# A change to a kernel

A Trainium2 kernel in raw Bass. Each change is traced through the code before it is run; then its result is given, and at the end why.

## The inputs

From the reference program:

~~~python
D_MODEL = 1024
BATCH = 1
SEQ = 256
DEPTH = 2
HEAD_DIM = 64
BLOCK = 128
A_HEADS = 8
A_KV_HEADS = 2
WINDOW = 128
B_HEADS = 8
FOX_BIAS_INIT = 3.0
C_HEADS = 8
IDX_HEADS = 4
IDX_DIM = 64
DSA_TOPK_MAX = 256
D_HEADS = 8
MLA_Q_RANK = 256
MLA_KV_RANK = 128
MLA_NOPE = 64
MLA_ROPE = 32
MLA_V = 64
ROPE_THETA = 10000.0
N_EXPERTS = 16
N_GROUPS = 4
EXPERTS_PER_GROUP = N_EXPERTS // N_GROUPS
TOPK_GROUPS = 1
TOPK_EXPERTS = 2
D_FF_EXPERT = 512
LN_EPS = 1e-5
RMS_EPS = 1e-6
ALPHA = (2 * DEPTH) ** 0.25
BETA = (8 * DEPTH) ** -0.25
N_EVEN = (DEPTH + 1) // 2
N_ODD = DEPTH // 2
MIX_WIDTH = A_HEADS * HEAD_DIM + B_HEADS * HEAD_DIM
EVEN_SIZES = (A_HEADS * HEAD_DIM, A_KV_HEADS * HEAD_DIM, A_KV_HEADS * HEAD_DIM,
              B_HEADS * HEAD_DIM, B_HEADS * HEAD_DIM, B_HEADS * HEAD_DIM, B_HEADS)
EVEN_VALUE_SLOTS = (2, 5)
ODD_VALUE_SLOTS = (2,)
N_SUB = 3
HALF_STEP = 0.5
D_FF = 2816
CONV_WIDTH = 4
EPS = 1e-6
LRU_WIDTH = D_MODEL
LRU_HEADS = 8
LRU_C = 8.0
def setup_inputs(seed=0):
    out = dict(first_inputs(seed))
    for name, value in second_inputs(seed + 1).items():
        if name != "x":
            out[name + "_2"] = value
    return out
def setup_inputs(seed=0):
    import zlib
    import numpy as np
    out = dict(_drawn_inputs(seed))
    spreads = {}
    factors = {'even_b_f': 40.008,
     'even_sinks': 2.713,
     'odd_q_norm': 8.0,
     'odd_kv_norm': 8.0,
     'lru_ba_2': 8.0,
     'lru_bx_2': 8.0,
     'ssd_conv_b_2': 3.327,
     'ssd_d_2': 3.231,
     'mlstm_conv_b_2': 2.97,
     'mlstm_norm_g_2': 2.886,
     'mlstm_skip_2': 4.309}
    for name, (base, spread) in spreads.items():
        noise = np.random.default_rng([zlib.crc32(name.encode()), seed]).standard_normal(out[name].shape)
        drawn = base * np.exp(spread * noise) if base else spread * noise
        out[name] = jnp.asarray(drawn.astype(out[name].dtype))
    for name, factor in factors.items():
        out[name] = (out[name] * factor).astype(out[name].dtype)
    return out
~~~

## The kernel

This version passes the check below. Parts that the changes do not touch are left out, as marked.

~~~python
from contextlib import ExitStack
import numpy as np
import concourse.bass as bass
from concourse import mybir
ALU = mybir.AluOpType
ACT = mybir.ActivationFunctionType
F32 = mybir.dt.float32
F32R = mybir.dt.float32r
AX = mybir.AxisListType
P = 128
T = 256
TT = T // P
# ... lines 13 to 15 left out
MW = P + T
# ... lines 17 to 54 left out
EVEN_IN, ODD_IN, HYB_IN = 2312, 1380, 4624
PW = 768
PC = 256
EVEN_SPANS = [(0, 256), (256, 1024), (1024, 1792), (1792, 2304)]
HYB_SPANS = [(1024, 1792), (1792, 2560), (4096, 4624), (2560, 3328), (3328, 4096), (0, 768), (768, 1024)]
C_ID, C_NEGW, C_NEGC, C_CAUS, C_TRIT, C_BD, C_COS, C_SIN, C_TIE, NCONST = np.cumsum(
# ... lines 61 to 63 left out
class Stage:
    def __init__(self, name, kind, n, u, cb, ub, v2, me):
# ... lines 66 to 69 left out
        self.pieces, self.used, self.n_proj, self.before = [], [], 0, None
# ... lines 71 to 90 left out
def constants():
# ... lines 92 to 106 left out
    c[:, C_COS:C_COS + 32] = np.cos(ang).reshape(TT, P, 16).transpose(1, 0, 2).reshape(P, 32)
    c[:, C_SIN:C_SIN + 32] = np.sin(ang).reshape(TT, P, 16).transpose(1, 0, 2).reshape(P, 32)
# ... lines 109 to 135 left out
def make_plan(a):
    items, plan = [], []
    def project(r, w, spans=None):
# ... lines 139 to 143 left out
        r.n_proj = len(r.pieces)
# ... lines 145 to 150 left out
    for name in STAGES:
# ... lines 152 to 183 left out
        for p in range(len(r.pieces)):
# ... lines 185 to 187 left out
            used += -(-r.pieces[p][3] // P) if name in ("hyb", "mlstm") and p < r.n_proj else 1
# ... lines 189 to 197 left out
    for r, after in zip(work, work[1:]):
        after.before = r
    for r, after in zip(plan, plan[1:]):
        r.scaled_by_pool = r.kind in ("even", "moe", "odd") and after.kind in ("even", "moe", "odd")
    return items, plan, v2
def program(nc, a, out):
    items, plan, v2_end = make_plan(a)
    with ExitStack() as ctx:
        sems = {}
        def S(name):
            if name not in sems:
                sems[name] = ctx.enter_context(nc.semaphore(name))
            return sems[name]
# ... lines 211 to 217 left out
        CON = sb("CON", [P, NCONST])
# ... lines 219 to 234 left out
        WGH, WGL = (sb(n, [P, 2, 2 * KD * P], F32R) for n in ("WGH", "WGL"))
        XTB = sb("XTB", [P, 2, KD, T], F32R)
        XTH, XTL = XTB[:, 0, :, :], XTB[:, 1, :, :]
        with nc.sbuf_tensor("AR", [P, NAR], F32) as AR:
# ... lines 239 to 249 left out
        ID = CON[:, C_ID:C_ID + P]
# ... lines 251 to 265 left out
            def c(self, ins):
                self.n += 1
                ins.then_inc(S(self.name), 1)
                self.e.wait_ge(S(self.name), self.n)
        def bc(ap, shape):
            return ap.to_broadcast(shape)
# ... lines 272 to 274 left out
        LG = carve(A0 + 1024, 2, MW)
        PB = carve(A0 + 1024 + 2 * MW, 2, MW)
# ... lines 277 to 287 left out
        TMO = carve(0, TT, ODD_IN)
        WUQ = carve(TT * ODD_IN, 2, 768)
        DQ = carve(A1, TT, 8, 96)
        DKV = carve(A1 + 1536, TT, 8, 128)
        DK = carve(A1 + 3584, TT, 8, 96)
        SELM = carve(A1 + 5120, MW)
        SCR = carve(A1 + 5120 + MW, MW)
        TMPS = carve(A1 + 5120 + 2 * MW, MW)
        CQT = carve(A1 + 6272, 3, T)
        WUKV = carve(A1 + 6272 + 768, 1024)
        KZO = CQT[:, 0:2, :]
        CQN = DKV[:, :, 0:3, :]
        QIT = DQ.rearrange("p t h d -> p (t h d)")[:, 0:5 * T].rearrange("p (h t) -> p h t", t=T)
# ... lines 301 to 308 left out
        IOTA, EID, RANK, SLOTC, IOTA2, SLOTC2, FOLD = (
            MC[:, c0 - C_IOTA:c0 - C_IOTA + n] for c0, n in
# ... lines 311 to 367 left out
        def units_of(name):
# ... lines 369 to 377 left out
            else:
# ... lines 379 to 381 left out
                for h in range(8):
                    out_.append(Head(kind="dsa", h=h, scale=HD ** -0.5, at=HD * h, q=QK[:, (h // 2) % 2, 0:T],
                                     k=KZO[:, h % 2, :], v=TMO[:, :, 576:640]))
# ... lines 385 to 403 left out
        TILE_OF = {r.name: [(p, j) for p in range(r.n_proj) for j in range(-(-r.pieces[p][3] // P))]
# ... lines 405 to 538 left out
        def _(pool):
# ... lines 540 to 577 left out
            gmul(G4, G4, bc(by_row.unsqueeze(3), (P, 48, 4, 8)), ALU.mult).then_inc(S("fold"), 1)
            gmul(K4, K4, bc(WQKV[:, 0, :, :].unsqueeze(2), (P, 16, 4, 4)), ALU.mult).then_inc(S("fold"), 1)
# ... lines 580 to 592 left out
            for n, r in enumerate(plan):
# ... lines 594 to 646 left out
                if r.name == "mlstm":
# ... lines 648 to 650 left out
                    for h in range(4):
# ... lines 652 to 655 left out
                        for dst, w in zip(BDS[h], (0, 2)):
                            for j in range(4):
                                ins = nc.gpsimd.tensor_tensor(
                                    dst[:, j, :].rearrange("p (n o) -> p n o", o=4),
                                    bc(WQKV[:, w, 4 * h + j, :].unsqueeze(1), (P, 32, 4)),
                                    CON[:, C_BD:C_BD + 128].rearrange("p (n o) -> p n o", o=4), ALU.mult)
# ... lines 662 to 669 left out
        def _(pe):
# ... lines 671 to 689 left out
            def out_rows(r, half=0):
                for q in range(4):
                    out_piece(r, r.n_proj + 4 * half + q, 2 * q, r.sb + KD // 2 * (1 + half))
            def out_piece(r, p, k0, split):
# ... lines 694 to 698 left out
                for k, t in sorted(by_k, key=lambda x: x[1]) if last else by_k:
                    if last and k == 0 and t == 1:
                        ins.then_inc(S("y0"), 1)
                    for q, (x_, w_) in enumerate(((XTH, hi), (XTH, lo), (XTL, hi))):
                        for h in range(2):
                            ins = mm(PSY[:, t, 512 * h:512 * h + 512], x_[:, k0 + k, t * P:(t + 1) * P],
                                     w_[:, k, 512 * h:512 * h + 512], start=p == r.n_proj and k == 0 and q == 0,
                                     stop=last and k == 1 and q == 2, skip_group_check=True)
                ins.then_inc(S("w_used"), 1)
            def project(r, evac):
                for p in range(r.n_proj):
                    w, i, c0 = r.pieces[p][3], p // 3, PC * (p % 3)
# ... lines 711 to 716 left out
                    if c0 == 0 and i >= 2:
# ... lines 718 to 720 left out
                    for t in range(TT):
                        for k in range(KD):
                            if p == 0 and t == 0 and k % 2 == 0:
                                pe.wait_ge(S("x_low"), r.sb + k // 2 + 1)
                            for q, (x_, w_) in enumerate(((XTH, hi), (XTH, lo), (XTL, hi))):
                                ins = mm(PS[:, 4 * (i % 2) + 2 * t + c0 // 512, c0 % 512:c0 % 512 + w],
# ... lines 727 to 744 left out
            def attention(r, units):
                groups = GROUPS[r.name]
                first = {i: g for g, (_, i) in enumerate(groups)}
                def transposed(g):
# ... lines 749 to 752 left out
                    for t in range(TT):
# ... lines 754 to 763 left out
                        elif kind == "mla":
                            nc.tensor.transpose(q_[0:96, :], DQ[:, t, i, :], ID)
                            ins = nc.tensor.transpose(k_[0:96, :], DK[:, t, i, :], ID)
                        else:
                            h = i - 8
                            ins = nc.tensor.transpose(q_, TMO[:, t, HD * h:HD * h + P], ID)
                            if i == 8:
                                ins = nc.tensor.transpose(k_[0:HD, :], TMO[:, t, 512:576], ID)
                    ins.then_inc(S("qk_ps"), 1)
                def scores(i):
# ... lines 774 to 777 left out
                    for t, (c0, c1) in enumerate(BLK):
                        ins = mm(PS[:, 2 + b, c0:c1], w.q[:, t * P:(t + 1) * P], w.k[:, 0:c1 - c0],
                                 start=True, stop=True)
                    ins.then_inc(S("scores"), 1)
                def probs(i):
# ... lines 783 to 786 left out
                    for c in range(3):
                        ins = nc.tensor.transpose(PS[:, 4 + b, c * P:(c + 1) * P], PB[:, b, c * P:(c + 1) * P], ID)
# ... lines 789 to 829 left out
            def odd(r):
# ... lines 831 to 834 left out
                for h in range(5):
                    for t in range(TT):
                        ins = nc.tensor.transpose(PS[0:HD, h // 2, (h % 2) * T + t * P:(h % 2) * T + (t + 1) * P],
                                                  TMO[:, t, 640 + HD * h:640 + HD * (h + 1)], ID)
                ins.then_inc(S("odd_ps"), 1)
                pe.wait_ge(S("qit"), 3)
                for h in range(4):
                    for t, (c0, c1) in enumerate(BLK):
                        ins = mm(PS[:, 4 + h, c0:c1], QIT[0:HD, h, t * P:(t + 1) * P], QIT[0:HD, 4, 0:c1 - c0],
                                 start=True, stop=True)
                    ins.then_inc(S("dots"), 1)
                pe.wait_ge(S("odd_made"), 1)
# ... lines 847 to 852 left out
                pe.wait_ge(S("odd_made"), 2)
                for t in range(TT):
                    for c0, c1 in ((0, 512), (512, 768)):
                        for k in range(2):
                            ins = mm(PS[:, 4 + 2 * t + c0 // 512, 0:c1 - c0], CQT[:, k, t * P:(t + 1) * P],
                                     WUQ[:, k, c0:c1], start=k == 0, stop=k == 1)
# ... lines 859 to 864 left out
                pe.wait_ge(S("odd_made"), 3)
# ... lines 866 to 940 left out
            def moe(r):
# ... lines 942 to 1062 left out
                def marks(i):
# ... lines 1064 to 1071 left out
                    if i >= DENSE:
                        col_ = [bc(MKR[:, j, i - 1:i], (P, P)) for j in range(TT)]
# ... lines 1074 to 1172 left out
            def hyb(r):
# ... lines 1174 to 1212 left out
                def spread(h):
# ... lines 1214 to 1216 left out
                    one = bc(ID[:, h:h + 1], (P, P))
                    tri = CON[:, C_CAUS:C_CAUS + P]
# ... lines 1219 to 1238 left out
                def lru_out(q):
                    out_piece(r, r.n_proj + q, 2 * q, r.sb + KD // 2)
# ... lines 1241 to 1255 left out
            def mlstm(r):
# ... lines 1257 to 1285 left out
                def scores(h):
# ... lines 1287 to 1303 left out
                    one, tri = bc(ID[0:4, h:h + 1], (4, P)), CON[:, C_CAUS:C_CAUS + P]
# ... lines 1305 to 1315 left out
                def values(h):
                    pe.wait_ge(S("pm"), h + 1)
                    pe.wait_ge(S("v2"), 2 * (h + 1))
                    for t in range(TT):
                        for s in range(t + 1):
                            c0 = s * T if t == s else P
                            ins = mm(PS[:, 4, MW + t:MW + t + 1], PM[:, c0:c0 + P], ONES[:, 0:1],
                                     start=s == 0, stop=s == t)
                    for t in range(TT):
                        for s in range(t + 1):
                            c0 = s * T if t == s else P
                            ins = mm(PS[:, 6 + t, :], PM[:, c0:c0 + P], VM[:, s, :], start=s == 0, stop=s == t)
# ... lines 1328 to 1344 left out
                for q in range(4):
                    out_piece(r, r.n_proj + q, 2 * q, r.sb + KD // 2)
# ... lines 1347 to 1377 left out
        def _(act):
# ... lines 1379 to 1423 left out
            def high(r, p):
                if p >= len(r.pieces):
                    return
                n = r.pieces[p][0]
                act.wait_ge(S(f"w_land{n % SLOTS}"), LANDS[n])
                if p >= 2:
                    act.wait_ge(S("w_used"), r.used[p - 2])
                elif r.before and r.before.kind == "moe":
                    act.wait_ge(S("m_used"), N_PIECE * (r.before.me + 1) - 2)
                elif r.cb:
                    act.wait_ge(S("gate_up"), r.cb - 1 + (p + len(r.pieces)) % 2)
                raw, hi, _ = piece(r, p)
                f(hi, raw, ACT.Copy).then_inc(S("piece_hi"), 1)
            def prepare(r):
# ... lines 1438 to 1440 left out
                elif r.items:
                    split_high(r, 0, True)
                else:
                    high(r, 0)
                    high(r, 1)
            def gate_row_out(r):
                act.wait_ge(S("row_ps"), r.v2 + 1)
                f(ROWB[:, 0, :], PS[:, 6:8, :].rearrange("p j n -> p (j n)"), ACT.Copy).then_inc(S("row"), 1)
            def attention(r, units):
                n = len(units)
                first = {i: g for g, (_, i) in enumerate(GROUPS[r.name])}
                def copies(g):
                    kind, i = GROUPS[r.name][g]
                    w, b = units[i], g % 2
                    act.wait_ge(S("qk_ps"), GROUP_BASE[r.name] + g + 1)
                    q_, k_ = PS[:, b, 0:T], PS[:, b, T:2 * T]
                    if kind == "window":
                        if i >= 4:
                            act.wait_ge(S("scores"), r.ub + i - 2)
                        f(w.q, q_, ACT.Copy, scale=w.scale).then_inc(S("qk"), 1)
                        if i % 4 == 0:
                            for m in range(2):
                                f(KZ[HD * m:HD * m + HD, i // 2 + m, :], k_[0:HD, :], ACT.Copy).then_inc(S("qk"), 1)
                    elif kind == "fox":
                        if i >= 12:
                            act.wait_ge(S("scores"), r.ub + i - 2)
                        for m in range(2):
                            rows = slice(HD * m, HD * m + HD)
                            f(units[i + m].q[0:HD, :], q_[rows, :], ACT.Copy, scale=w.scale).then_inc(S("qk"), 1)
                            f(units[i + m].k[0:HD, :], k_[rows, :], ACT.Copy).then_inc(S("qk"), 1)
                    elif kind == "mla":
                        if i >= 2:
                            act.wait_ge(S("scores"), r.ub + i - 1)
                        f(w.q[0:96, :], q_[0:96, :], ACT.Copy, scale=w.scale).then_inc(S("qk"), 1)
                        f(w.k[0:96, :], k_[0:96, :], ACT.Copy).then_inc(S("qk"), 1)
                    else:
                        act.wait_ge(S("scores"), r.ub + (7 if i == 8 else 8 if i == 10 else i - 2))
                        f(w.q, q_, ACT.Copy, scale=w.scale).then_inc(S("qk"), 1)
                        if i == 8:
                            for m in range(2):
                                f(KZO[HD * m:HD * m + HD, m, :], k_[0:HD, :], ACT.Copy).then_inc(S("qk"), 1)
                for i in range(n + 2):
                    if i in first:
                        copies(first[i])
                    if i >= 2:
                        u, b = r.ub + i - 2, i % 2
                        act.wait_ge(S("pt_ps"), u + 1)
                        if u >= 2:
                            act.wait_ge(S("o_ps"), u - 1)
                        f(PT[:, b, :], PS[:, 4 + b, 0:MW], ACT.Copy).then_inc(S("pt"), 1)
                    if 1 <= i <= n:
                        u, w, b = r.ub + i - 1, units[i - 1], (i - 1) % 2
                        act.wait_ge(S("nm"), u + 1)
                        if u >= 2:
                            act.wait_ge(S("pt_ps"), u - 1)
                        if w.kind == "window":
                            c(f(ES[:, b, :], NM[:, b, :], ACT.Exp, bias=SINK[:, w.h:w.h + 1]))
                        for t, (c0, c1) in enumerate(BLK):
                            f(PB[:, b, c0:c1], LG[:, b, c0:c1], ACT.Exp, bias=NM[:, b, t:t + 1],
                              accum_out=SM[:, b, t:t + 1]).then_inc(S("p"), 1)
            def even(r):
                trn_out(r, r.u)
                prepare(r)
                act.dma_start(CON[:, P:NCONST], a["const"][:, P:NCONST]).then_inc(S("con_load"), 16)
                for i in range(3):
                    for p in range(3 * i, 3 * i + 3 if i < 2 else 8):
                        high(r, p + 2)
                    act.wait_ge(S("w_used"), r.used[3 * i + 2])
                    f(TM[:, :, PW * i:PW * (i + 1)],
                      PS[:, 4 * (i % 2):4 * (i % 2) + 4, :].rearrange("p (t h) n -> p t (h n)", t=TT)[:, :, 0:PW],
                      ACT.Copy).then_inc(S("tm_even"), 1)
                    if i == 1:
                        softplus_exp(SPW[0:8, 2, :], SPW[0:8, 1, :])
                attention(r, units_of("even"))
                high(r, r.n_proj + 1)
                trn_out(r, r.u + 1)
                for p in range(r.n_proj, len(r.pieces)):
                    high(r, p + 2)
                prepare(AFTER[r.name])
                norm_roots(r)
# ... lines 1521 to 1527 stand in the diff
                      PS[:, 4 * i:4 * i + 4, :].rearrange("p (t h) n -> p t (h n)", t=TT)[:, :, 0:w],
                      ACT.Copy).then_inc(S("tm_odd"), 1)
                act.wait_ge(S("tm_odd"), 2)
                for m, (c0, c1) in enumerate(((964, 1220), (1220, 1348))):
                    for t in range(TT):
                        c(f(XN[:, 0, 0:c1 - c0], TMO[:, t, c0:c1], ACT.Square, scale=(c1 - c0) ** -0.5,
                            accum_out=SSQ4[:, 2 * m + t:2 * m + t + 1]))
                act.wait_ge(S("odd_ps"), 1)
                for b in range(3):
                    m = 2 if b < 2 else 1
# ... lines 1538 to 1543 stand in the diff
                    f(CQT[:, k, :], PS[:, k, 0:T], ACT.Copy, scale=g).then_inc(S("cqt"), 1)
                act.wait_ge(S("odd_ps"), 3)
                f(DQ.rearrange("p t h d -> p t (h d)"),
                  PS[:, 4:8, :].rearrange("p (t h) n -> p t (h n)", t=TT)[:, :, 0:768], ACT.Copy).then_inc(S("dqkv"), 1)
                act.wait_ge(S("odd_ps"), 4)
                f(DKV.rearrange("p t h d -> p t (h d)"),
                  PS[:, 0:4, :].rearrange("p (t h) n -> p t (h n)", t=TT), ACT.Copy).then_inc(S("dqkv"), 1)
                attention(r, units_of("odd"))
                trn_out(r, r.u + 1)
                for p in range(r.n_proj, len(r.pieces)):
                    high(r, p + 2)
                prepare(AFTER[r.name])
                norm_roots(r)
            def mod_load(r, m):
                if m >= TURN * (3 if r.kind == "moe" else 4):
                    return
                q = TURN * MOD_TURNS[r.name] + m
                turn, k = q // TURN, q % TURN
                if q >= 2:
                    act.wait_ge(S("mod_acc"), q - 1)
                src = a["ada_w_2"][turn // 9, k * P:(k + 1) * P, AW * (turn % 9):AW * (turn % 9 + 1)]
                act.dma_start(ADW[:, q % 2, :], src).then_inc(S(f"mod_land{q % 2}"), 16)
            def expert_high(r, p):
                base = N_PIECE * r.me
                if p >= N_PIECE:
                    return
                act.wait_ge(S(f"m_land{p % 6}"), 16 * (NE * r.me + p // 6 + 1))
                if p >= 4:
                    act.wait_ge(S("m_used"), base + p - 3)
                elif p >= 2:
                    act.wait_ge(S("w_used"), r.wb)
                elif r.before:
                    act.wait_ge(S("w_used"), r.before.used[p - 2])
                raw, hi, _ = expert_piece(r, p)
                f(hi, raw, ACT.Copy).then_inc(S("m_hi"), 1)
            def split_high(r, j, gate_up):
                s, b = (r.n + j // CH) % SLOTS, j % 2
                gu, dn = raw_slot(r, j)
                if gate_up:
                    act.wait_ge(S(f"f_land{s}"), GU_LANDS[r.n + j // CH])
                    if j >= 2:
                        act.wait_ge(S("gate_up"), r.cb + j - 1)
                    elif r.before and r.before.kind == "moe":
                        act.wait_ge(S("m_used"), N_PIECE * (r.before.me + 1) - 2)
                    elif r.before and r.before.items:
                        act.wait_ge(S("gate_up"), r.cb + j - 1)
                    elif r.before:
                        act.wait_ge(S("w_used"), r.before.used[j - 2])
                    f(WGH[:, b, :].rearrange("p (k f) -> p k f", f=P), gu, ACT.Copy).then_inc(S("hi_gu"), 1)
                else:
                    act.wait_ge(S(f"w_land{s}"), LANDS[r.n + j // CH])
                    if j >= 2:
                        act.wait_ge(S("w_used"), r.wb + j - 1)
                    f(WDH[:, b, :], dn, ACT.Copy).then_inc(S("hi_dn"), 1)
            def hidden_start(r):
                split_high(r, 1, True)
                if r.wb:
                    act.wait_ge(S("w_used"), r.wb)
                split_high(r, 0, False)
            def hidden_layer(r):
                modulated = r.name in MOD_TURNS
                after = AFTER[r.name] if r.name in AFTER else None
                for j in range(CH * r.items):
                    if after and early(after) and not exists(r, j, 1):
                        if after.items:
                            split_high(after, 0, True)
                        else:
                            high(after, 0)
                    act.wait_ge(S("gate_up"), r.cb + j + 1)
                    if j >= 2:
                        act.wait_ge(S("hidden"), r.cb + j - 1)
                    f(SG[:, j % 2, :], PS[:, 4 + j % 2, 0:T], ACT.Silu).then_inc(S("silu"), 1)
                    if modulated and j and j % 5 < 4:
                        mod_load(r, TURN * (j // 5) + 2 * (j % 5) + 1)
                    if exists(r, j, 2):
                        split_high(r, j + 2, True)
                    if exists(r, j, 1):
                        split_high(r, j + 1, False)
                    if modulated and (j + 1) % 5 < 4:
                        mod_load(r, TURN * ((j + 1) // 5) + 2 * ((j + 1) % 5))
                if after and not after.items:
                    if not early(after):
                        high(after, 0)
                    high(after, 1)
# ... lines 1628 to 1770 left out
            def hyb(r):
# ... lines 1772 to 1776 left out
                for f_, k in enumerate(HYB_TILES):
                    p = TILE_OF["hyb"][f_][0]
                    if f_ + 1 == len(HYB_TILES) or TILE_OF["hyb"][f_ + 1][0] != p:
                        high(r, p + 2)
# ... lines 1781 to 1819 left out
                for h in range(16):
# ... lines 1821 to 1823 left out
                    for t, (c0, c1) in enumerate(((0, T), (T, MW))):
                        f(EH[:, h % 2, c0:c1], PS[:, 4 + h % 2, c0:c1], ACT.Exp,
                          bias=ACD[:, 16 * t + h:16 * t + h + 1]).then_inc(S("eh"), 1)
                    if h in (7, 10):
                        high(r, r.n_proj + h // 3)
                    if h == 14:
                        high(r, r.n_proj + 4)
                act.wait_ge(S("sq_out"), 1)
                f(H2_RS[:, 0, :], H2_RS[:, 0, :], ACT.Sqrt).then_inc(S("sd"), 1)
                high(r, r.n_proj + 5)
                act.wait_ge(S("sq_out"), 2)
                f(H2_RS[:, 1, :], H2_RS[:, 1, :], ACT.Sqrt).then_inc(S("sd"), 1)
                for p in range(r.n_proj + 4, len(r.pieces)):
                    high(r, p + 2)
# ... lines 1838 to 1850 left out
            def mlstm(r):
# ... lines 1852 to 1854 left out
                for f_ in range(32):
                    if f_ % 2 == 1:
                        high(r, (f_ + 1) // 2 + 1)
# ... lines 1858 to 1870 left out
                for h in range(4):
# ... lines 1872 to 1887 left out
                    for t, (c0, c1) in enumerate(((0, T), (T, MW))):
                        f(EM[:, c0:c1], PS[:, 4, c0:c1], ACT.Exp, bias=GTOK[:, 0, t, h:h + 1]).then_inc(S("em_exp"), 1)
# ... lines 1890 to 1892 left out
                for p in range(r.n_proj, len(r.pieces)):
                    high(r, p + 2)
# ... lines 1895 to 1897 left out
            act.dma_start(CON[:, 0:P], a["const"][:, 0:P]).then_inc(S("con_load"), 16)
# ... lines 1899 to 1903 left out
        def _(dve):
# ... lines 1905 to 1908 left out
            def mark():
                marks[0] += 1
                return V.memset(MARKS[0:1, marks[0]:marks[0] + 1], 0.0)
# ... lines 1912 to 1921 left out
            def softplus(out_, x_, a_, e, d, w, beside=None):
# ... lines 1923 to 1925 left out
                mark().then_inc(S("sp_a"), 1)
# ... lines 1927 to 1941 left out
            def low(r, p):
                if p >= len(r.pieces):
                    return
                dve.wait_ge(S("piece_hi"), r.pb + p + 1)
                raw, hi, lo = piece(r, p)
                tt(lo, raw, hi.bitcast(F32), ALU.subtract).then_inc(S("piece_lo"), 1)
            def first_low(r, m):
# ... lines 1949 to 1952 left out
                else:
                    low(r, m)
# ... lines 1955 to 1964 left out
            def residual_norm(r):
# ... lines 1966 to 1977 left out
                for t in range(TT):
# ... lines 1979 to 1990 left out
                    mark().then_inc(S("var"), 1)
# ... lines 1992 to 1998 left out
                mark().then_inc(S("x_ready"), 1)
# ... lines 2000 to 2005 left out
            def diagonals(r):
                i = r.layer * 3 + r.sub
                c(tt(DG, bc(ID.unsqueeze(1), (P, KD, P)), bc(MODG[:, i, :].unsqueeze(2), (P, KD, P))))
                mark().then_inc(S("diag"), 1)
# ... lines 2010 to 2021 left out
            def attention(r, units, beside=None):
                n = len(units)
                for i in range(n + 2):
# ... lines 2025 to 2030 left out
                    if i < n:
# ... lines 2032 to 2035 left out
                        s, lg = PS[:, 2 + b, 0:MW], LG[:, b, :]
                        slope = 2.0 ** -(w.h + 1)
                        if w.kind == "window":
                            stt(lg, CON[:, C_NEGW:C_NEGW + MW], slope, s, ALU.mult, ALU.add).then_inc(S("logits"), 1)
                        elif w.kind == "dsa":
                            stt(lg, CON[:, C_NEGC:C_NEGC + MW], slope, s, ALU.mult, ALU.add).then_inc(S("logits"), 1)
                            dve.wait_ge(S("logits"), u + 1)
                            c(tt(lg, lg, SELM, ALU.add))
                        elif w.kind == "mla":
                            tt(lg, s, CON[:, C_CAUS:C_CAUS + MW], ALU.add).then_inc(S("logits"), 1)
                        else:
                            for t, (c0, c1) in enumerate(BLK):
                                ins = stt(lg[:, c0:c1], s[:, c0:c1], CTOK[:, t, w.h:w.h + 1],
                                          CON[:, C_CAUS + c0:C_CAUS + c1], ALU.add, ALU.add)
                                if t == 0:
                                    c(ins)
                            ins.then_inc(S("logits"), 1)
                        dve.wait_ge(S("logits"), u + 1)
                        for t, (c0, c1) in enumerate(BLK):
                            ins = V.tensor_reduce(NM[:, b, t:t + 1], lg[:, c0:c1], AX.X, ALU.max, negate=True)
                            if t == 0 or w.kind == "window":
                                c(ins)
                        if w.kind == "window":
                            ins = ts(NM[:, b, :], NM[:, b, :], NSINK[:, w.h:w.h + 1], None, ALU.min)
                        ins.then_inc(S("nm"), 1)
                    if beside:
                        beside(i)
                    if i >= 2:
                        u, w, b = r.ub + i - 2, units[i - 2], i % 2
                        dve.wait_ge(S("o_ps"), u + 1)
                        tt(XN[:, :, w.at:w.at + HD], PS[:, 6 + b, 0:2 * HD].rearrange("p (t d) -> p t d", t=TT),
                           bc(RC[:, b, :].unsqueeze(2), (P, TT, HD))).then_inc(S("o"), 1)
                dve.wait_ge(S("o"), r.ub + n)
            def columns():
                for t in range(ROW_TILES):
                    m = min(P, NROWS - t * P)
                    dve.wait_ge(S("cols_ps"), t + 1)
                    V.tensor_copy(COL[:, t * P:t * P + m], PS[:, 4 + t, 0:m]).then_inc(S("cols"), 1)
                dve.wait_ge(S("cols"), ROW_TILES)
                mark().then_inc(S("cols_done"), 1)
            def even(r):
                dve.wait_ge(S("x_load"), 32)
                for t in range(TT):
                    mark().then_inc(S(f"xn{t}"), 1)
                first_low(r, 0)
                split_x(r)
                first_low(r, 1)
                low(r, 2)
                V.memset(QF[HD:P, :, :], 0.0)
                low(r, 3)
                V.memset(KF[HD:P, :, :], 0.0)
                c(V.memset(KZ, 0.0))
                low(r, 4)
                V.tensor_copy(QF[HD:HD + 8, :, :], bc(ID[HD:HD + 8, HD:HD + 8].unsqueeze(2), (8, 8, T)))
                dve.wait_ge(S("small_load"), 16 * N_SMALL)
                c(ts(NSINK, SINK[:, :], -1.0))
                for p in range(5, 8):
                    low(r, p)
                dve.wait_ge(S("w_used"), r.forget_used)
                ts(SPW[0:8, 0, :], PS[0:8, 3, 0:T], -1.0, BF[0:8, 0:1], ALU.mult, ALU.subtract).then_inc(S("forget"), 1)
                dve.wait_ge(S("forget"), 1)
                def last_low(k):
                    if k == 1:
                        low(r, 8)
                softplus(SPW[0:8, 5, :], *[SPW[0:8, k, :] for k in range(5)], beside=last_low)
                c(V.tensor_tensor_scan(NCT[0:8, :], ONES[0:8, :], SPW[0:8, 5, :], 0.0, ALU.mult, ALU.add))
                ts(CT[0:8, :], NCT[0:8, :], -1.0).then_inc(S("ct"), 1)
                V.tensor_copy(KF[HD:HD + 8, :, :], bc(NCT[0:8, :].unsqueeze(1), (8, 4, T)))
                columns()
                low(r, 9)
                dve.wait_ge(S("ct_ps"), 1)
                V.tensor_copy(CTOK.rearrange("p t h -> p (t h)"), PS[:, 4, 0:16]).then_inc(S("ctok"), 1)
                dve.wait_ge(S("ctok"), 1)
                dve.wait_ge(S("con_load"), 32)
                dve.wait_ge(S("fold"), N_FOLD)
                attention(r, units_of("even"))
                for t in range(TT):
                    mark().then_inc(S(f"xn{t}"), 1)
                low(r, r.n_proj + 1)
                split_x(r, True)
                for p in range(r.n_proj, len(r.pieces)):
                    low(r, p + 2)
                residual_norm(r)
            def rope(dst1, dst2, x1, x2, cos, sin, s4):
                for s_, (x_, y_) in zip(s4, ((x1, cos), (x2, sin), (x1, sin), (x2, cos))):
                    c(tt(s_, x_, y_))
                c(tt(dst1, s4[0], s4[1], ALU.subtract))
                c(tt(dst2, s4[2], s4[3], ALU.add))
            def odd(r):
                first_low(r, 0)
# ... lines 2126 to 2132 stand in the diff
                    c(ts(CQN[:, t, 0:2, :].rearrange("p k d -> p (k d)"), TMO[:, t, 964:1220], RS4[:, t:t + 1]))
                    c(ts(CQN[:, t, 2, :], TMO[:, t, 1220:1348], RS4[:, 2 + t:3 + t]))
                mark().then_inc(S("odd_made"), 1)
                c(ts(WI, TMO[:, :, 960:964], 1.0 / 16))
                for h in range(4):
                    dve.wait_ge(S("dots"), h + 1)
                    for t, (c0, c1) in enumerate(BLK):
                        dst = SCR if h == 0 else TMPS
                        c(ts(dst[:, c0:c1], PS[:, 4 + h, c0:c1], 0.0, WI[:, t, h:h + 1], ALU.max, ALU.mult))
                    if h:
# ... lines 2143 to 2164 stand in the diff
                            m8 = M8[:, 0:8] if b == 0 else M8B
                            c(V.max(m8, SCR[:, c0:c1]))
                            c(V.match_replace(SCR[:, c0:c1], m8, SCR[:, c0:c1], -3.0e38))
                    if i == 7:
                        c(ts(SELM, SCR, -2.0e38, None, ALU.is_le))
                        c(ts(SELM, SELM, 1.0, -NEG, ALU.subtract, ALU.mult))
                attention(r, units_of("odd"), select)
                for t in range(TT):
                    mark().then_inc(S(f"xn{t}"), 1)
                split_x(r, True)
                for p in range(r.n_proj, len(r.pieces)):
                    low(r, p + 2)
                residual_norm(r)
            def first_of(dst, x_, m, tie, n, tmp):
                c(V.tensor_reduce(m, x_, AX.X, ALU.max))
                c(tt(tmp, x_, bc(m.unsqueeze(2), (P, TT, n)), ALU.is_equal))
                c(tt(tmp, tmp, bc(tie.unsqueeze(1), (P, TT, n))))
                c(V.tensor_reduce(m, tmp, AX.X, ALU.max))
                c(tt(dst, tmp, bc(m.unsqueeze(2), (P, TT, n)), ALU.is_equal))
            def route(r):
                v = [RT[:, k, :].rearrange("p (t e) -> p t e", t=TT) for k in range(12)]
                aff, sel, one1, one2, tmp, w = v[0], v[1], v[2], v[3], v[4], v[5]
                grp, gone, gtmp = v[6][:, :, 0:4], v[7][:, :, 0:4], v[8][:, :, 0:4]
                m = RT[:, 9, 0:2]
                dve.wait_ge(S("m_prep"), 2 * r.me + 1)
                dve.wait_ge(S("later_load"), 16 * N_LATER)
                c(tt(sel, aff, bc(RB[:, :].unsqueeze(1), (P, TT, NE)), ALU.add))
                q = sel.rearrange("p t (g e) -> p t g e", g=4)
                for k, (i, j) in enumerate(((0, 1), (0, 2), (0, 3), (1, 2), (1, 3), (2, 3))):
                    c(tt(RP[:, :, :, k], q[:, :, :, i], q[:, :, :, j], ALU.add))
                c(V.tensor_reduce(grp, RP, AX.X, ALU.max))
                first_of(gone, grp, m, CON[:, C_TIE:C_TIE + 4], 4, gtmp)
                c(ts(gone, gone, 1.0, -NEG, ALU.subtract, ALU.mult))
                for t in range(TT):
                    c(tt(sel[:, t, :].rearrange("p (g e) -> p g e", g=4), sel[:, t, :].rearrange("p (g e) -> p g e", g=4),
                         bc(gone[:, t, :].unsqueeze(2), (P, 4, 4)), ALU.add))
                first_of(one1, sel, m, CON[:, C_TIE:C_TIE + NE], NE, tmp)
                c(stt(sel, one1, 10 * NEG, sel, ALU.mult, ALU.add))
                first_of(one2, sel, m, CON[:, C_TIE:C_TIE + NE], NE, tmp)
                c(tt(one1, one1, one2, ALU.add))
                mark().then_inc(S("m_route"), 1)
                c(tt(w, one1, aff))
                c(V.tensor_reduce(m, w, AX.X, ALU.add))
                c(V.reciprocal(m, m))
                c(tt(v[11], w, bc(m.unsqueeze(2), (P, TT, NE))))
            def rank(r):
                dve.wait_ge(S("con_load"), 32 + 32 * (r.me + 1))
                dve.wait_ge(S("m_route_ps"), 3 * r.me + 2)
                c(stt(KEY, PS[:, 1, 1:NE], 16.0, EID, ALU.mult, ALU.subtract))
                mark().then_inc(S("m_route"), 1)
                c(tt(CMP, bc(KEY.unsqueeze(1), (P, 15, 15)), bc(KEY.unsqueeze(2), (P, 15, 15)), ALU.is_gt))
                c(V.tensor_reduce(RK, CMP, AX.X, ALU.add))
                c(tt(OH, bc(RK.unsqueeze(1), (P, 15, 15)), bc(RANK.unsqueeze(2), (P, 15, 15)), ALU.is_equal))
                c(tt(CMP, OH, bc(EID.unsqueeze(1), (P, 15, 15))))
                c(V.tensor_reduce(IDF[:, 0:15], CMP, AX.X, ALU.add))
                V.tensor_copy(IDX[:, 0:15], IDF[:, 0:15]).then_inc(S("m_route"), 1)
            def reorder(r):
                c(V.memset(MRF, 0.0))
                for t in range(TT):
                    for k, dst in ((2, MRF), (11, GTR)):
                        v = RT[:, k, NE * t + 1:NE * t + NE]
                        c(tt(CMP, OH, bc(v.unsqueeze(1), (P, 15, 15))))
                        c(V.tensor_reduce(dst[:, t, 0:15], CMP, AX.X, ALU.add))
                V.tensor_copy(MKR[:, :, :], MRF).then_inc(S("m_route"), 1)
            def split_low(r, j, gate_up):
                b = j % 2
                gu, dn = raw_slot(r, j)
                if gate_up:
                    dve.wait_ge(S("hi_gu"), r.cb + j + 1)
                    high = WGH[:, b, :].bitcast(F32).rearrange("p (k f) -> p k f", f=P)
                    tt(WGL[:, b, :].rearrange("p (k f) -> p k f", f=P), gu, high, ALU.subtract).then_inc(S("lo_gu"), 1)
                else:
                    dve.wait_ge(S("hi_dn"), r.cb + j + 1)
                    tt(WDL[:, b, :], dn, WDH[:, b, :].bitcast(F32), ALU.subtract).then_inc(S("lo_dn"), 1)
            def mod_product(q):
                m = q % TURN
                dve.wait_ge(S(f"mod_land{q % 2}"), 16 * (q // 2 + 1))
                if m == 0:
                    if q:
                        dve.wait_ge(S("mod_ps"), q // TURN)
# ... lines 2245 to 2456 left out
            def hyb(r):
                begin(r)
                c(V.memset(RAW[:, :, 0:3], 0.0))
                mark().then_inc(S("hyb_made"), 1)
# ... lines 2461 to 2463 left out
                for f_, k in enumerate(HYB_TILES):
                    p = TILE_OF["hyb"][f_][0]
                    if f_ + 1 == len(HYB_TILES) or TILE_OF["hyb"][f_ + 1][0] != p:
                        low(r, p + 2)
# ... lines 2468 to 2473 left out
                    if f_ == 8:
# ... lines 2475 to 2478 left out
                        mark().then_inc(S("hyb_made"), 1)
                    if f_ == STEP_AT:
# ... lines 2481 to 2488 left out
                        mark().then_inc(S("hyb_made"), 1)
                    if f_ == LRU_AT + 10:
                        dve.wait_ge(S("a_squared"), 1)
                        c(stt(RG, H2, 1.0, RG, ALU.add, ALU.mult))
                        mark().then_inc(S("lru_one"), 1)
                        mark().then_inc(S("hyb_made"), 1)
# ... lines 2495 to 2512 left out
                for t in range(TT):
                    for j in range(2):
                        dve.wait_ge(S("xs_ps"), 2 * t + j + 1)
                        tt(XN[:, t, 512 * j:512 * j + 512].rearrange("p (h d) -> p h d", h=8),
                           PS[:, 4 + 2 * t + j, :].rearrange("p (h d) -> p h d", h=8),
                           bc(ACD[:, 32 + 16 * t + 8 * j:32 + 16 * t + 8 * j + 8].unsqueeze(2), (P, 8, 64)))\
                            .then_inc(S("xd"), 1)
                for g in range(2):
                    dve.wait_ge(S("cb_ps"), g + 1)
                    tt(CBM[:, g, :], PS[:, 2 + g, 0:MW], CON[:, C_TRIT:C_TRIT + MW]).then_inc(S("cbm"), 1)
# ... lines 2523 to 2536 left out
                for h in range(17):
# ... lines 2538 to 2542 left out
                    if h in (7, 10):
                        low(r, r.n_proj + h // 3)
# ... lines 2545 to 2550 left out
                    if h == 14:
                        low(r, r.n_proj + 4)
                ys(7)
                gated(1)
                def normed(g):
                    inverse(H2_RS[:, g, :], H2_RS[:, g, :], "hyb", g)
                    for k in range(4 * g, 4 * g + 4):
                        c(stt(ZH[:, k, :], ZH[:, k, :], col("ssd_norm_g_2", k), H2_RS[:, g, :], ALU.mult, ALU.mult))
                        if k % 2 == 1:
                            dve.wait_ge(S("w_used"), r.used[r.n_proj + k // 2])
# ... lines 2561 to 2563 left out
                low(r, r.n_proj + 5)
                normed(1)
                low(r, r.n_proj + 6)
                low(r, r.n_proj + 7)
                residual_gate(r)
            def mlstm(r):
# ... lines 2570 to 2574 left out
                for k in range(16):
                    if k % 2 == 0:
                        low(r, k // 2 + 2)
# ... lines 2578 to 2580 left out
                for p in range(10, 13):
                    low(r, p)
                def beside(k):
                    if k == 8:
                        low(r, 13)
                    if k == 4:
                        low(r, 14)
# ... lines 2588 to 2593 left out
                low(r, 15)
# ... lines 2595 to 2600 left out
                mark().then_inc(S("gtok_in"), 1)
                low(r, 16)
                low(r, 17)
# ... lines 2604 to 2610 left out
                def out_split(q):
                    low(r, r.n_proj + q + 2)
                    dve.wait_ge(S("w_used"), r.used[r.n_proj + q])
                    split_tiles(r.sb + KD + q, 2 * q, ZM[:, KD + 2 * q:KD + 2 * q + 2, :])
                probs(0)
                for h in range(4):
# ... lines 2617 to 2634 left out
                    mark().then_inc(S("hn"), 1)
# ... lines 2636 to 2648 left out
                    mark().then_inc(S("ym_read"), 1)
# ... lines 2650 to 2654 left out
                low(r, r.n_proj + 6)
                low(r, r.n_proj + 7)
# ... lines 2657 to 2674 left out
            else:
                for t in range(TT):
                    c(V.tensor_copy(XN[:, t, :], X[:, t, :]))
                    mark().then_inc(S("final"), 1)
# ... lines 2679 to 2690 left out
~~~

## The check

Each version is built for the chip and then run in the instruction-level simulator with its race detector on. The run must end, and the outputs must be finite and agree with the reference within bounds. A version can fail by a data race, a semaphore race, a deadlock, NaN or inf, wrong values, a read of memory that it has not written, or a refusal by the build. The simulator fills memory that was never written with NaN and refuses most reads of bytes that still belong to an earlier tile.

## Change 1, to the kernel above

~~~diff
--- before.py
+++ after.py
@@ -1521,7 +1521,7 @@
             def odd(r):
                 trn_out(r, r.u, norm=True)
                 for i, w in enumerate((PW, ODD_IN - PW)):
-                    for p in range(3 * i, 3 * i + 3):
+                    for p in range(3 * i, 3 * i + 3 - i):
                         high(r, p + 2)
                     act.wait_ge(S("w_used"), r.used[3 * i + 2])
                     f(TMO[:, :, PW * i:PW * i + w],
@@ -1538,6 +1538,7 @@
                     f(QIT[0:HD, 2 * b:2 * b + m, :],
                       PS[0:HD, b, 0:m * T].rearrange("p (m t) -> p m t", m=m), ACT.Copy).then_inc(S("qit"), 1)
                 f(SD4, SSQ4, ACT.Sqrt, bias=EPSC[:, 1:2]).then_inc(S("sd"), 1)
+                high(r, r.n_proj + 1)
                 act.wait_ge(S("odd_ps"), 2)
                 for k in range(3):
                     g = col("odd_q_norm", k) if k < 2 else col("odd_kv_norm")
@@ -2126,7 +2127,7 @@
                 split_x(r)
                 first_low(r, 1)
                 V.memset(QK[96:P, :, :], 0.0)
-                for p in range(r.n_proj):
+                for p in range(r.n_proj - 1):
                     low(r, p + 2)
                 inverse(RS4, SD4, "odd", "q")
                 for t in range(TT):
@@ -2143,22 +2144,22 @@
                         c(tt(SCR, SCR, TMPS, ALU.add))
                 c(tt(SCR, SCR, CON[:, C_CAUS:C_CAUS + MW], ALU.add))
                 mark().then_inc(S("odd_made"), 1)
+                cos, sin = (CON[:, c0:c0 + 32].rearrange("p (t d) -> p t d", t=TT) for c0 in (C_COS, C_SIN))
+                low(r, r.n_proj + 1)
+                KR = TMPS[:, 0:64].rearrange("p (t d) -> p t d", t=TT)
+                rope(KR[:, :, 0:16], KR[:, :, 16:32], TMO[:, :, 1348:1364], TMO[:, :, 1364:1380], cos, sin,
+                     [SELM[:, 32 * i:32 * i + 32].rearrange("p (t d) -> p t d", t=TT) for i in range(4)])
+                for t in range(TT):
+                    c(V.tensor_copy(DK[:, t, :, 64:96], bc(KR[:, t, :].unsqueeze(1), (P, 8, 32))))
                 dve.wait_ge(S("dqkv"), 1)
-                s4 = [SELM[:, 128 * i:128 * i + 128] for i in range(3)] + [TMPS[:, 0:128]]
-                for t in range(TT):
-                    cos = CON[:, C_COS + 16 * t:C_COS + 16 * t + 16]
-                    sin = CON[:, C_SIN + 16 * t:C_SIN + 16 * t + 16]
-                    rope(DQ[:, t, :, 64:80], DQ[:, t, :, 80:96], DQ[:, t, :, 64:80], DQ[:, t, :, 80:96],
-                         bc(cos.unsqueeze(1), (P, 8, 16)), bc(sin.unsqueeze(1), (P, 8, 16)),
-                         [s_.rearrange("p (h d) -> p h d", h=8) for s_ in s4])
-                    rope(TMPS[:, 128:144], TMPS[:, 144:160], TMO[:, t, 1348:1364], TMO[:, t, 1364:1380], cos, sin,
-                         [s_[:, 0:16] for s_ in s4])
-                    c(V.tensor_copy(DK[:, t, :, 64:96], bc(TMPS[:, 128:160].unsqueeze(1), (P, 8, 32))))
+                rope(DQ[:, :, :, 64:80], DQ[:, :, :, 80:96], DQ[:, :, :, 64:80], DQ[:, :, :, 80:96],
+                     bc(cos.unsqueeze(2), (P, TT, 8, 16)), bc(sin.unsqueeze(2), (P, TT, 8, 16)),
+                     [B_[:, i, 0:256].rearrange("p (t h d) -> p t h d", t=TT, h=8) for B_ in (LG, PB) for i in range(2)])
                 dve.wait_ge(S("dqkv"), 2)
                 c(V.tensor_copy(DK[:, 0, :, 0:64], DKV[:, 0, :, 0:64]))
                 c(V.tensor_copy(DK[:, 1, :, 0:64], DKV[:, 1, :, 0:64]))
+                mark().then_inc(S("odd_made"), 1)
                 c(V.memset(KZO, 0.0))
-                mark().then_inc(S("odd_made"), 1)
                 def select(i):
                     if i < 8:
                         for b, (c0, c1) in enumerate(BLK):
~~~

### Trace

1. The diff, hunk by hunk.
   - ACT `odd`: the piece loop becomes `range(3 * i, 3 * i + 3 - i)`, so one `high` call leaves it.
   - ACT `odd`: `high(r, r.n_proj + 1)` is added after the `SD4` square root and before `wait_ge(S("odd_ps"), 2)`.
   - DVE `odd`: the loop of `low` becomes `range(r.n_proj - 1)`.
   - DVE `odd`: `low(r, r.n_proj + 1)` comes after the second `odd_made`. The key rope goes ahead of the `dqkv` wait, with `KR` in `TMPS` and scratch in `SELM`. The query rope handles both token tiles at once with scratch in `LG` and `PB`. The third `odd_made` now precedes the `KZO` memset.

2. Piece counts. `ODD_IN` = 1380 splits into 768 and 612, that is widths 256, 256, 256, 256, 256, 100, so `n_proj` = 6. Before, ACT made pieces 2, 3, 4 at i=0 and 5, 6, 7 at i=1. Now i=0 gives p=0,1,2 and pieces 2, 3, 4, and i=1 gives p=3,4 and pieces 5, 6. The added call makes piece 7. The tail loop from `r.n_proj` continues with piece 8. DVE makes 2 to 6 for p=0..4, then 7, then 8 onward. Each piece is made once and in order, so `piece_hi` and `piece_lo` keep their meaning. The indices `r.used[2]` and `r.used[5]` are unaltered.

3. Can the later piece 7 block a queue? `high(r, 7)` waits for its landing and for `w_used` at `r.used[5]`, which ACT already met before its second `TMO` copy. `low(r, 7)` waits for `piece_hi` at `r.pb + 8`. On ACT that follows `wait_ge(S("odd_ps"), 1)` and three `qit` copies. PE raises `odd_ps` to 1 from transposes of `TMO`, which need nothing from piece 7. DVE reaches `low(7)` after `odd_made` 2, so PE is free to go on with `WUQ`. If the omitted load queue holds a later load behind this `piece_lo`, neither `high(7)` nor `low(7)` depends on `WUQ`, `cqt` or `dqkv`, so the increment still arrives. The landing of piece 7 itself depends on earlier lows, all issued before. No cycle forms.

4. Overwrite of the split buffers by piece 7. The `w_used` wait in `high` covers the reader of piece 5 in the same half, and `low` follows `high` through `piece_hi`. PE needs piece 7 only in `out_piece`, after attention. The raw slot is read by ACT and then by DVE, whose `piece_lo` comes later than before, so a load gated on it is only delayed.

5. The key rope. `C_COS` holds (t, 16) per partition by `transpose(1, 0, 2)`, so `"p (t d) -> p t d"` gives [P, 2, 16]. `TMO[:, :, 1348:1364]` is [P, 2, 16], `KR[:, :, 0:16]` is [P, 2, 16], and the scratch slices `SELM[:, 0:32]` to `SELM[:, 96:128]` have the same shape. The four products are cos·x1, sin·x2, sin·x1, cos·x2, then a difference and a sum, as before. `DK[:, t, :, 64:96]` takes a broadcast [P, 8, 32] of `KR[:, t, :]`. All bytes of `KR` are written through `c`, which waits for completion, before the copy. This matters because the Trainium skill's VectorE page warns that back-to-back ops on the engine do not make a read after write safe.

6. Are these places free before `dqkv` 1? Offsets from `A1`: `DQ` 0 to 1536, `DKV` 1536 to 3584, `DK` 3584 to 5120, `SELM` 5120 to 5504, `SCR` 5504 to 5888, `TMPS` 5888 to 6272, `CQT` from 6272. `QIT` takes 1280 floats of `DQ` and `CQN` lies in `DKV`. So what ACT and PE handle of `AR` at that time (`QIT`, `CQN`, `CQT`, `WUQ`, `WUKV`, and `DQ` and `DKV`, which ACT writes) misses `DK`, `SELM` and `TMPS`. `TMPS` was last read by the `SCR` add under `c`. `SELM` gets its mask only in `select(7)`.

7. The query rope. `DQ[:, :, :, 64:80]` is [P, 2, 8, 16], with three free dims. `cos.unsqueeze(2)` is [P, 2, 1, 16], broadcast to [P, 2, 8, 16]. Each scratch, `LG[:, 0]`, `LG[:, 1]`, `PB[:, 0]`, `PB[:, 1]`, has 384 floats and lends 256 = 2·8·16. Is the operand legal? The Trainium skill's VectorE operand page gives the tensor-tensor layout three 3-D patterns, and its SBUF page counts partitions separately, so three free dims fit. The in-place destination is written only after all four products completed.

8. Does `LG` or `PB` hold live data? The value of `A0` is left out. In `odd` attention, DVE writes `LG` and ACT writes `PB` while `DQ`, `DK`, `DKV` and `TMO` still serve later units, so they must be disjoint from those. `WUQ` spans 2760 to 4296; even on overlap, its PE reads ended before ACT could raise `dqkv` to 1. `WUKV` and `CQT` sit above `A1`. The next writer of `LG` is DVE itself. ACT's first write of `PB` waits for `nm` at `r.ub + 1`, which DVE raises after the ropes. That orders the new use.

9. The third `odd_made`. Before it come the ropes and both `DK[..., 0:64]` copies, all under `c`, so PE transposes of `DQ` and `DK` see finished bytes. Now `KZO` is cleared after PE is released. Is `KZO` touched meanwhile? It is `CQT[:, 0:2, :]`; PE's reads of `CQT` fed the matmuls whose evacuations gave `dqkv` 1 and 2, both waited for. The units that use `KZO` are the `dsa` ones from i=8. ACT writes it in `copies` at step 8, after step 7 waited for `nm` at `r.ub + 7`, raised by DVE in attention, after `c(V.memset(KZO, 0.0))` completed. PE reads `KZO` for unit 8 after ACT's `qk`. The memset is thus ordered ahead of both.

10. Other waits. `inverse(RS4, SD4, "odd", "q")` depends on the root that ACT issues before the new `high`, so it needs nothing from piece 7. The number of `mark` calls is unchanged. Where a second `rope` call per tile vanished, no semaphore other than the own counter of `c` went with it.

11. Weighing. No wait is lost, shapes agree and each moved write has an ordering. The riskiest new access is the `KZO` memset behind `odd_made` 3, closed by `act.wait_ge(S("nm"), u + 1)` in the steps before unit 8. Next is the scratch in `PB`, closed by the same wait at the first unit. The left-out address of `A0` and the load queue leave a small remainder. The forecast is that the version passes.

Verdict before the run: it passes the check (chance of passing: 90 in 100).

### Result

The version passed the check. It also gave the right result on a Trainium2 chip.

## Why change 1 passed

A near version failed with a data race:

~~~text
RaceCondition: Single-core race (core 0)
WRITE(AR) without proper synchronization with prior op READ(AR) which is PE instruction #2758, but this WRITE is only synchronized with PE instructions through #2745.
Prior Instruction I-4764 :  PE Matmult out=[dt.float32@PS_set+3584:[[4096, 128], [1, 256]]] in=[dt.float32@AR_set+3272:[[16192, 128], [1, 256]], dt.float32@AR_set+14336:[[16192, 128], [1, 128]]] start_tensor_calc=True stop_tensor_calc=False tile_size=(128, 128) tile_position=(0, 0) 
Current Instruction I-20087 : DVE Memset wait:S[dve_step]>=167 out=[dt.float32@AR_set+14208:[[16192, 128], [1, 512]]] mode=Const constant=0  update:S[dve_step]++1
~~~

From that version to this one:

~~~diff
--- before.py
+++ after.py
@@ -2152,5 +2152,4 @@
                 for t in range(TT):
                     c(V.tensor_copy(DK[:, t, :, 64:96], bc(KR[:, t, :].unsqueeze(1), (P, 8, 32))))
-                c(V.memset(KZO, 0.0))
                 dve.wait_ge(S("dqkv"), 1)
                 rope(DQ[:, :, :, 64:80], DQ[:, :, :, 80:96], DQ[:, :, :, 64:80], DQ[:, :, :, 80:96],
@@ -2161,4 +2160,5 @@
                 c(V.tensor_copy(DK[:, 1, :, 0:64], DKV[:, 1, :, 0:64]))
                 mark().then_inc(S("odd_made"), 1)
+                c(V.memset(KZO, 0.0))
                 def select(i):
                     if i < 8:
~~~

`KZO` is `CQT[:, 0:2, :]`, so clearing it destroys the operand of the `WUQ` matmuls. In this version the clear follows both `dve.wait_ge(S("dqkv"), 1)` and `dve.wait_ge(S("dqkv"), 2)`. ACT raises `dqkv` to 1 only after `act.wait_ge(S("odd_ps"), 3)` and its copy of those products into `DQ`. PE's increment for that stands in left-out lines.

The near version put `c(V.memset(KZO, 0.0))` ahead of the first wait. Its message names the pair. The Memset writes 512 elements from `AR` 14208, which is `CQT` planes 0 and 1. The matmul reads 128 elements from 14336, which is `CQT[:, 0, P:2 * P]`. It also reads 256 from 3272, which is `WUQ[:, 0, 512:768]` (2760 + 512). Its output, `PS` 3584, is bank 7 = 4 + 2·1 + 1, so t=1, c0=512, k=0. DVE was ordered only through PE #2745, while this read is #2758. The rule that such a read and write need an ordering comes from the message.

Clearing after `odd_made` 3 is also safe. `KZO` serves only the `dsa` units, and ACT fills it at step 8. At step 7 ACT waited for `nm` at `r.ub + 7`, which DVE raises only after the memset completed under `c`.

The trace in hindsight. The forecast was right. Step 9 decided it: it tied `KZO` to `CQT`, the `dqkv` waits to PE's reads, and `nm` at `r.ub + 7` to ACT's later fill; all three recount correctly. Step 3's "depends on earlier lows" about the landing of piece 7, and step 4's words on the raw slot, rested on left-out load code. Step 8 lacked `A0` and inferred the place of `LG` and `PB` from their use in attention. The pass settles these doubts for this program in the simulator, and the chip run gave the right result. The message also fixes `A1` at 14208 − 6272 = 7936, which is above `WUQ`'s end at 4296, as step 6 needed.

To carry over. When a memset of a buffer that aliases a matmul operand is moved across waits, find which wait proves the last PE read finished, and which later wait holds the next writer until the memset is done.
